# A change to a kernel

A Trainium2 kernel in Tile. Each change is traced through the code before it is run; then its result is given, and at the end why.

## The inputs

From the reference program:

~~~python
D_MODEL = 2048
BATCH = 1
SEQ = 256
DEPTH = 1
HEAD_DIM = 128
MIX_WIDTH = D_MODEL
FOURIER_WIDTH = MIX_WIDTH // 4
ATTN_WIDTH = MIX_WIDTH - FOURIER_WIDTH
N_Q_HEADS = ATTN_WIDTH // HEAD_DIM
GQA_GROUP = 3
N_KV_HEADS = N_Q_HEADS // GQA_GROUP
KV_WIDTH = N_KV_HEADS * HEAD_DIM
FOURIER_GROUP_DIM = 128
N_FOURIER_GROUPS = FOURIER_WIDTH // FOURIER_GROUP_DIM
IN_WIDTH = ATTN_WIDTH + 2 * KV_WIDTH + FOURIER_WIDTH
WINDOW = 128
BLOCK = 128
D_FF = ((8 * D_MODEL // 3 + 127) // 128) * 128
CONV_WIDTH = 3
EPS = 1e-6
NEG_INF = -1e30
kernel_name = "hybrid_window_gqa_fnet_convffn_block"
_drawn_inputs = setup_inputs
def setup_inputs(seed: int = 0) -> dict:
    key = jax.random.key(seed)
    ks = jax.random.split(key, 16)
    f32 = jnp.float32
    x = jax.random.normal(ks[0], (BATCH, SEQ, D_MODEL), f32)
    norm1_g = 1.0 + 0.02 * jax.random.normal(ks[1], (D_MODEL,), f32)
    w_in = jax.random.normal(ks[2], (D_MODEL, IN_WIDTH), f32) * D_MODEL ** -0.5
    sink = 0.5 * jax.random.normal(ks[3], (N_Q_HEADS,), f32)
    w_fourier = jax.random.normal(ks[4], (N_FOURIER_GROUPS, FOURIER_GROUP_DIM, FOURIER_GROUP_DIM), f32) * FOURIER_GROUP_DIM ** -0.5
    attn_out_g = 1.0 + 0.02 * jax.random.normal(ks[5], (ATTN_WIDTH,), f32)
    fourier_out_g = 1.0 + 0.02 * jax.random.normal(ks[6], (FOURIER_WIDTH,), f32)
    w_out = jax.random.normal(ks[7], (MIX_WIDTH, D_MODEL), f32) * MIX_WIDTH ** -0.5
    norm2_g = 1.0 + 0.02 * jax.random.normal(ks[8], (D_MODEL,), f32)
    w_up = jax.random.normal(ks[9], (D_MODEL, 2 * D_FF), f32) * D_MODEL ** -0.5
    dw_w = jax.random.normal(ks[10], (CONV_WIDTH, 1, D_FF), f32) * CONV_WIDTH ** -0.5
    dw_b = 0.02 * jax.random.normal(ks[11], (D_FF,), f32)
    w_down = jax.random.normal(ks[12], (D_FF, D_MODEL), f32) * D_FF ** -0.5
    normf_g = 1.0 + 0.02 * jax.random.normal(ks[13], (D_MODEL,), f32)
    return {"x": x, "norm1_g": norm1_g, "w_in": w_in, "sink": sink, "w_fourier": w_fourier,
            "attn_out_g": attn_out_g, "fourier_out_g": fourier_out_g, "w_out": w_out,
            "norm2_g": norm2_g, "w_up": w_up, "dw_w": dw_w, "dw_b": dw_b, "w_down": w_down,
            "normf_g": normf_g}
def setup_inputs(seed=0):
    import zlib
    import numpy as np
    out = dict(_drawn_inputs(seed))
    spreads = {}
    factors = {'attn_out_g': 4.24,
     'fourier_out_g': 7.13,
     'norm2_g': 4.707,
     'dw_b': 6.794,
     'normf_g': 2.775}
    for name, (base, spread) in spreads.items():
        noise = np.random.default_rng([zlib.crc32(name.encode()), seed]).standard_normal(out[name].shape)
        drawn = base * np.exp(spread * noise) if base else spread * noise
        out[name] = __import__('jax').numpy.asarray(drawn.astype(out[name].dtype))
    for name, factor in factors.items():
        out[name] = (out[name] * factor).astype(out[name].dtype)
    return out
~~~

## The kernel

This version passes the check below. Parts that the changes do not touch are left out, as marked.

~~~python
from contextlib import ExitStack
import concourse.bass as bass
import concourse.tile as tile
from concourse import mybir
from concourse._compat import with_exitstack
from concourse.masks import make_identity
F32 = mybir.dt.float32
F32R = mybir.dt.float32r
AF = mybir.ActivationFunctionType
ALU = mybir.AluOpType
P = 128
D = 2048
# ... lines 13 to 21 left out
DFF = 5504
NF = DFF // P
EPS = 1e-6
WINDOW = 128
FAR = 1e32
WARM = 7
U_HEAD, U_ROW = 16, 768
H = S // 2
N_POS = 3 * H
SHIFT = 16
PRODUCT_SHIFT = 28
V_G2, V_GA, V_GF, V_DW, V_DB, V_SINK = 0, 16, 28, 32, 161, 204
V_N = 216
class Joined:
    def __init__(self, a, b, n):
        self.parts, self.n = (a, b), n
    def __getitem__(self, key):
        s = key[1]
        if s.stop <= self.n:
            return self.parts[0][:, s]
        return self.parts[1][:, s.start - self.n : s.stop - self.n]
def slopes():
    def pow2(n):
        start = 2.0 ** (-8.0 / n)
        return [start ** (i + 1) for i in range(n)]
    return pow2(8) + pow2(16)[0::2][: NH - 8]
QK_ORDER = []
for _g in range(NKV):
    QK_ORDER += [("k", _g)] + [("q", _g * GQA + _i) for _i in range(GQA)]
FLIPS = range(NH - 1)
SOON = (NH - 3, NH - 2)
QK_FIRST = {n: (2, 2) if n in (8, 12) else (1, 0) for n in range(16)}
N_U, N_V, N_QK = 0, 4, 8
# ... lines 55 to 68 stand in the diff
            return (g, *divmod(j - first, n))
    return None
def ff_items():
    def ups(first, end):
        return [(kind, j) for j in range(first, end) for kind in ("gate", "val")]
    firsts = [first for first, _ in GROUPS] + [LATE[0], NF]
    items = ups(0, firsts[1])
# ... lines 76 to 82 stand in the diff
        assert not (todo["u"] or todo["s"]), (g, todo)
    return items + [("last", c) for c in range(4)]
@with_exitstack
def block_kernel(
    ctx: ExitStack,
    tc: tile.TileContext,
    x: bass.AP,
    w_u_x: bass.AP,
    vecs: bass.AP,
    wf: bass.AP,
    w_in: bass.AP,
    w_out: bass.AP,
    w_up: bass.AP,
    w_down_two: bass.AP,
    w_down: bass.AP,
    w_down_late: bass.AP,
    w_down_last: bass.AP,
    normf_g: bass.AP,
    c_pos: bass.AP,
    c_chan: bass.AP,
    c_rel: bass.AP,
    out: bass.AP,
):
    nc = tc.nc
    SL = slopes()
    ctx.enter_context(tc.manual_schedule())
    base = ctx.enter_context(tc.tile_pool(name="base", bufs=1))
    wp = ctx.enter_context(tc.tile_pool(name="wp", bufs=1))
    mm = ctx.enter_context(tc.tile_pool(name="mm", bufs=4, space=bass.MemoryType.PSUM))
    dn = ctx.enter_context(tc.tile_pool(name="dn", bufs=4, space=bass.MemoryType.PSUM))
    def f32(ap):
        return ap.bitcast(F32)
    def bank(pool, name):
        return pool.tile([P, 512], F32, tag=pool.name, name=name)
    units = [(w_u_x[i], 2048) for i in range(4)] + [(w_in[i], 2048) for i in range(20)]
    units += [(w_out[i], 2048) for i in range(16)]
    shifts = [(SHIFT, SHIFT)] * 8 + [(0, SHIFT)] * 16 + [(0, 0)] * 16
    n_front = len(units)
    items, up_index = ff_items(), {}
    for n, it in enumerate(items):
        if it[0] == "product":
            continue
        up_index[n] = len(units)
        if it[0] in ("gate", "val"):
            units.append((w_up[2 * it[1] + (it[0] == "val")], 2048))
# ... lines 128 to 134 stand in the diff
    RAW = 3
    raws, halves = {}, {}
    def load(i):
        if i < len(units) and i not in raws:
            src, n = units[i]
            raws[i] = wp.tile([P, 2048], F32, tag="raw", name=f"raw{i}", bufs=RAW)
            nc.sync.dma_start(raws[i][:, 0:n], src)
    def parts_of(i):
        halves[i] = tuple(
            wp.tile([P, 2176], F32R, tag=h, name=f"{h}{i}", bufs=3)[:, s : s + 2048]
            for h, s in zip(("hi", "lo"), shifts[i])
        )
        return halves[i]
    def split_high(i, o=0, n=2048, tiles=parts_of):
        if i >= len(units):
            return
        if i not in halves:
            tiles(i)
        s = slice(o, min(o + n, units[i][1]))
        nc.scalar.activation(halves[i][0][:, s], raws[i][:, s], AF.Copy)
    def split_low(i, o=0, n=2048, reload=True):
        if i >= len(units):
            return
        hi, lo = halves[i]
        s = slice(o, min(o + n, units[i][1]))
        nc.vector.tensor_tensor(lo[:, s], raws[i][:, s], f32(hi[:, s]), ALU.subtract)
        if s.stop == units[i][1] and reload:
            load(i + RAW)
            load_more(i + RAW)
    def split(i):
        split_high(i)
# ... lines 166 to 225 left out
    ps = bank(dn, "ps_warm")
    for _ in range(WARM):
# ... lines 228 to 235 left out
    def rstd_of(ssq, width, name, n=2, r=None):
        var = base.tile([P, n], F32, tag="var" + name, name="var" + name)
        nc.vector.tensor_scalar(var, ssq, 1.0 / width, EPS, ALU.mult, ALU.add)
        if r is None:
# ... lines 240 to 242 left out
    def row_ssq(parts, t, c, b, name):
        junk = wp.tile([P, 512], F32, tag="junk", name=f"junk{name}{c}{b}")
        nc.scalar.activation(
            junk, t[:, b, :], AF.Square, accum_out=parts[:, b, c : c + 1]
        )
    rows = ctx.enter_context(tc.tile_pool(name="rows", bufs=1, space=bass.MemoryType.DRAM))
# ... lines 249 to 265 left out
        return d
    def blocks_in(d, t):
        nc.sync.dma_start(t, d.rearrange("(s f) i q r -> (f i) s (q r)", f=4))
    def moving_weights(hi, lo, n, kk, act, b, ps, first, last, q0=0):
        for q, k in enumerate(kk, q0):
            ah = act(k)[:, b * P : (b + 1) * P]
            al = act(k)[:, S + b * P : S + (b + 1) * P]
            wh, wl = hi[:, q * n : (q + 1) * n], lo[:, q * n : (q + 1) * n]
            nc.tensor.matmul(ps, ah, wh, start=first and q == q0, stop=False)
            nc.tensor.matmul(ps, al, wh, start=False, stop=False)
            nc.tensor.matmul(
                ps, ah, wl, start=False, stop=last and q == q0 + len(kk) - 1
            )
    def still_weights(hi, lo, ps, kk, first=(0, 0)):
        todo = [list(kk), list(kk)]
        order = [(i, todo[i].pop(0)) for i in range(2) for _ in range(first[i])]
        while todo[0] or todo[1]:
            order += [(i, todo[i].pop(0)) for i in range(2) if todo[i]]
        for n, (i, k) in enumerate(order):
            x = slice(0, S if i else 2 * S)
            nc.tensor.matmul(
                ps[:, x], (hi, lo)[i][:, k * P : (k + 1) * P], hk(k)[:, x],
                start=n == 0 and k == 0, stop=n == len(order) - 1 and k == NK - 1,
            )
    def hk(k):
        return hT[k // 4][:, k % 4, :]
    def step(i, ahead=2):
        if i + ahead == n_front + 1:
            split_high(i + ahead)
# ... lines 295 to 303 stand in the diff
        run(before, i)
        work(*halves.pop(i))
        run(beside, i)
        step(i)
        run(behind, i)
    for c in range(4):
        t = base.tile([P, 4, 512], F32R, tag=f"hT{c}", name=f"hT{c}")
        hT.append(t)
    ps_u = [bank(mm, f"ps_u{b}") for b in range(2)]
    for k in range(NK):
        c, q = k // 4, k % 4
        if q == 0:
            hi, lo = (t.rearrange("p (k c) -> p k c", k=4) for t in parts_of(c))
        n = 1 if c < 2 else 2
        if k in (0, 2):
            nc.vector.tensor_copy(hi[:, q, :], u_part(k, 0, FW)[:, 0, :])
        split_scaled(hk(k), u_part(k, FW, S)[:, 0, :], g1[:, k : k + 1])
        if q % n == 0:
            w, h = u_part(k, 0, FW, n), hi[:, q : q + n, :]
            if k not in (0, 2):
                nc.scalar.activation(h, w, AF.Copy)
            nc.vector.tensor_tensor(lo[:, q : q + n, :], w, f32(h), ALU.subtract)
        if k < 4:
            for p, w in enumerate([hi, hi, lo]):
                for b in range(2):
                    o = p % 2 * S + b * P
                    nc.tensor.matmul(
                        ps_u[b], hk(k)[:, o : o + P], w[:, q, :],
                        start=k == 0 and p == 0, stop=False,
                    )
        else:
            for b in range(2):
                moving_weights(
                    *halves[c], 512, [k], hk, b, ps_u[b], False, k == NK - 1, q0=q
                )
        if q == 3:
            del halves[c]
# ... lines 341 to 371 left out
    def row_parts(name):
        return [
            ph.tile([P, 2, FW], F32R, tag=f"{name}_{p}", name=f"{name}_{p}")
# ... lines 375 to 385 left out
    def fold_back():
        t = folded.pop("turned")
# ... lines 388 to 392 left out
    def fold():
        back = folded.pop("back")
# ... lines 395 to 399 left out
    def fold_low():
        for q in range(2):
            nc.vector.tensor_tensor(u_lo[:, q, :], folded.pop(q), f32(u_hi[:, q, :]), ALU.subtract)
# ... lines 403 to 408 left out
    def token_row_in():
        row_in(held.pop("row"), r1b)
# ... lines 411 to 417 left out
    at(behind, 4, token_row_out)
    at(behind, 5, query_scales)
    at(behind, 6, fold)
    at(beside, 7, fold_low)
    cat = {}
    def feature_out(ps, slot, g, sq, first):
        t = cat_pool.tile([P, 512], F32R, tag="cat", name=f"cat{slot}")
        one = sq
        if not first:
            one = wp.tile([P, 512], F32, tag="junk", name=f"sq{slot}")[:, 0:S]
        nc.scalar.activation(one, ps, AF.Square)
        split_scaled(t, ps, g)
        cat[slot] = t
        if not first:
# ... lines 432 to 436 left out
        w = ph.tile([P, S], F32, tag="add", name=f"sums_{part}", bufs=2)
# ... lines 438 to 454 left out
    held = {}
    def fourier_positions():
# ... lines 457 to 459 left out
        cos, last, od, sin = pos[:, 0:H], pos[:, H : H + 1], pos[:, 2 * H - odd : 2 * H], pos[:, 2 * H :]
        nc.scalar.activation(pos_s[:, H:], cos, AF.Copy)
        nc.scalar.activation(pos_s[:, H - 1 : H], last, AF.Copy)
# ... lines 463 to 467 left out
        for src, (hi, lo) in (
            (chan, (chan_parts[:, 0, :], chan_parts[:, 1, :])), (wfs, wfs_parts)
        ):
            nc.vector.tensor_copy(hi, src)
            nc.vector.tensor_tensor(lo, src, f32(hi), ALU.subtract)
    def fourier_weights():
        for part in range(2):
            ps = held["g", part] = bank(dn, f"ps_g{part}")
# ... lines 476 to 480 left out
    def fourier_weights_out():
        for part in range(2):
            nc.scalar.activation(Gs[part], held.pop(("g", part)), AF.Copy)
    us = {}
    def fourier_rows(g):
        ps = held["f", g] = bank(dn, f"ps_f{g}")
# ... lines 487 to 497 left out
    def fourier_rows_out(g):
        ps = held.pop(("f", g))
# ... lines 500 to 508 left out
    def fourier_channels(g):
        ps = held["y", g] = bank(dn, f"ps_y{g}")
# ... lines 511 to 515 left out
    def fourier_channels_copy(g):
        h, ps = ph.tile([P, S], F32, tag="tmp", name=f"yh{g}", bufs=2), held.pop(("y", g))
# ... lines 518 to 523 left out
    def fourier_channels_join(g):
        h = held.pop(("h", g))
# ... lines 526 to 531 left out
    def fourier_channels_out(g):
        feature_out(held.pop(("y", g)), NH + g, vcol(V_GF + g), sq_f, g == 0)
# ... lines 534 to 542 left out
    at(before, 6, fourier_weights)
    at(beside, 6, fourier_weights_out)
    at(beside, 8, lambda: rows_out(v_hi, v_lo, ps_v))
    for g in range(NG):
        at(before, 9, fourier_rows, g)
        at(beside, 9 + g // 2, fourier_rows_out, g)
    at(behind, 8, distances)
    def fourier_channels_steps():
        for g in range(NG):
            i = 10 + g
            at(before, i, fourier_channels, g)
            at(beside, i, fourier_channels_copy, g)
            at(behind, i, fourier_channels_join, g)
            at(beside, i + 1, fourier_channels_out, g)
        at(behind, N_OUT + 1, total_scale, sq_f, "f", FW)
    ps_v = [bank(mm, f"ps_v{b}") for b in range(2)]
    for c in range(4):
        def work(hi, lo):
            for b in range(2):
                moving_weights(
# ... lines 563 to 567 left out
    def qk_out(kind, h, ps):
        tmp = ph.tile([P, S], F32, tag="tmp", name=f"tmp_{kind}{h}", bufs=2)
        nc.scalar.activation(tmp, ps[:, S : 2 * S], AF.Copy)
        add = ph.tile([P, S], F32, tag="add", name=f"add_{kind}{h}", bufs=2)
        nc.vector.tensor_tensor(add, ps[:, 0:S], tmp, ALU.add)
        if kind == "k":
            nc.vector.tensor_tensor(add, add, r1b, ALU.mult)
        st["add", kind, h] = add
    def qk_parts(kind, h):
        add = st.pop(("add", kind, h))
        t = ph.tile([P, 512], F32R, tag=f"{kind}T", name=f"{kind}T{h}", bufs=2)
        if kind == "k":
# ... lines 580 to 583 left out
        qk_sb[kind, h] = t
    def scores(h):
        ps = st["s", h] = bank(dn, f"ps_s{h}")
        qT, kT = qk_sb.pop(("q", h)), qk_sb["k", h // GQA]
# ... lines 588 to 596 left out
    def scores_out(h):
        ps = st.pop(("s", h))
# ... lines 599 to 628 left out
    def turn(h):
        ps = st["t", h] = bank(dn, f"ps_t{h}")
        sc = st.pop(("sc", h))[0]
# ... lines 632 to 638 left out
    def turn_out(h):
        ps = st.pop(("t", h))
# ... lines 641 to 647 left out
    def flip_out(h):
        sc = st.pop(("sc", h))[0]
# ... lines 650 to 652 left out
    def flip_in(h):
        t = ph.tile([P, 512], F32, tag="sc", name=f"flop{h}", bufs=4)
        t = st["t", h] = t.rearrange("p (s c) -> p s c", s=2)
        blocks_in(st.pop(("d", h)), t)
    def flip_parts(h):
        t = st.pop(("t", h)).rearrange("p s (q b j) -> p s b q j", q=4, b=2)
# ... lines 659 to 662 left out
        hi, lo = (x.rearrange("p (s b q j) -> p s b q j", s=2, b=2, q=4) for x in pt)
# ... lines 664 to 667 left out
    def values(h):
        g = h // GQA
        pt = st.pop(("p", h))
        ps = st["o", h] = bank(dn, f"ps_o{h}")
# ... lines 672 to 680 left out
    def values_out(h):
        feature_out(st.pop(("o", h))[:, 0:S], h, vcol(V_GA + h), sq_a, h == 0)
# ... lines 683 to 685 left out
    for i in range(N_QK, N_OUT + 8):
        heads = {i - s: h for (kind, h), s in slot_of.items() if kind == "q"}
        new = [kh for kh, s in slot_of.items() if i - s == 1]
        for n, h in sorted(heads.items()):
            if n == values_at(h):
                at(before, i, values, h)
        if 4 in heads and heads[4] not in FLIPS:
            at(before, i, turn, heads[4])
        if 2 in heads:
            at(before, i, scores, heads[2])
        for kind, h in new:
            at(beside, i, lambda k=kind, h=h: qk_out(k, h, st.pop(("ps", k, h))))
        for n, h in sorted(heads.items()):
            if n == values_at(h) - 1 and h in FLIPS:
                at(beside, i, flip_parts, h)
        for kind, h in new:
            at(beside, i, qk_parts, kind, h)
        for n, h in sorted(heads.items()):
# ... lines 704 to 713 left out
        if 2 in heads:
            at(behind, i, exps, heads[2])
    fourier_channels_steps()
    for n, (kind, h) in enumerate(QK_ORDER):
        def work(hi, lo):
            ps = st["ps", kind, h] = bank(mm, f"ps_{kind}{h}")
# ... lines 720 to 723 left out
    added = set()
# ... lines 725 to 750 left out
    def flip_x_in(c):
        t = turned_tiles(c)[1]
        t = st["x", c] = t.rearrange("p (k c) -> p k c", k=4)
        blocks_in(st.pop(("d", "x")), t)
    def flip_x_parts(c):
        x = st.pop(("x", c)).rearrange("p k (q b j) -> p k b q j", q=4, b=2)
# ... lines 757 to 768 left out
        hT2.append(t)
    at(behind, N_OUT + 5, total_scale, sq_a, "a", AW)
    ps_a = {}
    for n, (c, kq) in enumerate(OUT_ORDER):
        i = N_OUT + n
        def work(hi, lo):
            if kq == 0:
                ps_a[c] = [bank(mm, f"ps_a{c}{b}") for b in range(2)]
            if kq == 3:
                ps_a[c, "f"] = [bank(dn, f"ps_ff{c}{b}") for b in range(2)]
            ps = ps_a[c] if kq < 3 else ps_a[c, "f"]
            for b in range(2):
                moving_weights(
                    hi, lo, 512, range(4 * kq, 4 * kq + 4), cat.get, b, ps[b],
# ... lines 783 to 785 left out
        if kq >= 2:
            part = "a" if kq == 2 else "f"
            ps = ps_a[c] if kq < 3 else ps_a[c, "f"]
            last = c in added
# ... lines 790 to 793 left out
            at(behind if (c, kq) == (0, 2) else beside, i + 1, out_add, c, part, ps)
            if last:
                at(behind, i + 1, out_sums, c)
                at(behind, i + 1, flip_x_out, c)
# ... lines 798 to 800 left out
    assert not (before or beside or behind), (before, beside, behind)
    fp = ctx.enter_context(tc.tile_pool(name="fp", bufs=2))
    hT[:] = hT2
    r2b = fp.tile([P, S], F32, tag="r2b", name="r2b", bufs=1)
    parts = {}
    gate_out, sums_of, act = {}, {}, {}
    def own_tiles(i):
        halves[i] = tuple(
            fp.tile([P, 2048], F32R, tag="rawd", name=f"{h}{i}") for h in ("hi", "lo")
        )
    def shifted_tiles(i):
        own_tiles(i)
        hi, lo = halves[i]
        end = fp.tile([P, S], F32R, tag="cv", name=f"lo_end{i}")
        n = (NK - 1) * P
        halves[i] = hi, Joined(lo[:, SHIFT : SHIFT + n], end[:, SHIFT : SHIFT + P], n)
    def scaled_sum(ps, name):
        tmp = fp.tile([P, S], F32, tag="ftmp", name=f"ft_{name}")
        nc.scalar.activation(tmp, ps[:, S : 2 * S], AF.Copy)
        add = fp.tile([P, S], F32, tag="fadd", name=f"fa_{name}", bufs=3)
        nc.vector.tensor_tensor(add, ps[:, 0:S], tmp, ALU.add)
        nc.vector.tensor_tensor(add, add, r2b, ALU.mult)
        sums_of[name] = add
    def gate_conv(j):
        ga = sums_of.pop(f"g{j}")
        w = [vcol(V_DW + 3 * j + i) for i in range(3)]
        cv = fp.tile([P, S], F32, tag="cv", name=f"cv{j}")
        nc.scalar.activation(cv, ga, AF.Identity, bias=vcol(V_DB + j), scale=w[1])
        nc.vector.scalar_tensor_tensor(
            cv[:, 1:S], ga[:, 0 : S - 1], w[0], cv[:, 1:S], ALU.mult, ALU.add
        )
        nc.vector.scalar_tensor_tensor(
            cv[:, 0 : S - 1], ga[:, 1:S], w[2], cv[:, 0 : S - 1], ALU.mult, ALU.add
        )
        gate_out[j] = cv
    def gate_gelu(j):
        cv = gate_out[j]
        nc.scalar.activation(cv, cv, AF.Gelu)
    def val_mult(j):
        va, ge = sums_of.pop(f"v{j}"), gate_out.pop(j)
        if j >= LATE[0]:
            q = j - LATE[0]
            if q % 2 == 0:
                tag = ("va", "va", "op_P1", "op_N5")[q // 2]
                act["pair"] = fp.tile(
                    [P, 2, 512], F32R, tag=tag, name=f"act_{j}", bufs=3 if tag == "va" else 1
                )
            nc.vector.tensor_tensor(va, va, ge, ALU.mult)
            sums_of[j] = va
            act[j] = act["pair"][:, q % 2, :]
            return
        g, half, q = group_of(j)
# ... lines 853 to 860 stand in the diff
    PLACE.update({"N5": (1, 1), "P6": (0, 0), "P7": (0, 1), "N3": (1, 0)})
    def block_of(g, name):
# ... lines 863 to 868 stand in the diff
        nc.scalar.activation(o[:, 0], a, AF.Copy)
# ... lines 870 to 875 stand in the diff
            tt(a11, a10, a11, ALU.subtract)
            tt(a10, a00, a10, ALU.subtract)
        else:
            tt(a00, a11, a00, ALU.subtract)
            tt(a01, a00, a01, ALU.add)
    ring, ring_tiles = [(g, c, w) for g in range(len(GROUPS)) for c in range(2) for w in "abdc"], {}
    ring_next = [0]
    def weights_of(g, c, w):
        n = c * 4 + "abcd".index(w)
        return w_down_two[n] if g == 0 else w_down[8 * (g - 1) + n]
    def ring_tile(g, tag, name, bufs):
        t = fp.tile([P, 2048], F32, tag=tag, name=name, bufs=bufs)
        return t[:, 0 : 512 * GROUPS[g][1]]
    def ring_load():
        if ring_next[0] < len(ring):
            key = ring[ring_next[0]]
            ring_next[0] += 1
            ring_tiles[key] = ring_tile(key[0], "rawd", "rawd%d%d%s" % key, 2)
            nc.sync.dma_start(ring_tiles[key], weights_of(*key))
    pending = []
    def split_product(g, c, p):
        raw = {w: ring_tiles.get((g, c, w)) for w in "abcd"}
        x = ring_tiles["x"]
        src = {"P1": raw["a"], "N3": raw["d"], "P7": raw["b"], "P2": raw["c"]}.get(p, x)
        hi, lo = (
            wp.tile([P, 2176], F32R, tag=h, name=f"{h}_{p}_{g}{c}", bufs=3)[
                :, PRODUCT_SHIFT : PRODUCT_SHIFT + 512 * GROUPS[g][1]
            ]
            for h in ("hi", "lo")
        )
        halves["product", g, c, p] = (hi, lo)
        nc.scalar.activation(hi, src, AF.Copy)
        nc.vector.tensor_tensor(lo, src, f32(hi), ALU.subtract)
        if p in ("P1", "P7", "N3", "P2"):
            ring_load()
        elif p == "N5":
            nc.gpsimd.dma_start(x, weights_of(g, c, "d"), accum_op=ALU.add)
        elif p == "P6":
            nc.gpsimd.dma_start(x, weights_of(g, c, "c"), accum_op=ALU.add)
        elif p == "N4" and (g, c) != (len(GROUPS) - 1, 1):
            pending.append(lambda: first_sums(g + c, 1 - c))
# ... lines 917 to 921 left out
    def split_item(n):
        if n >= len(items):
            return
        it = items[n]
        if n in up_index:
            split(up_index[n])
            if pending:
                pending.pop(0)()
        else:
            while pending:
                pending.pop(0)()
            split_product(*it[1:])
    def ff_step(n):
        run(beside, n)
        split_item(n + 2)
        run(behind, n)
    def up_posts(n, kind, j, ps):
        if kind == "gate":
            at(beside, n + 1, scaled_sum, ps, f"g{j}")
            at(beside, n + 2, gate_conv, j)
            at(behind, n + 2, gate_gelu, j)
        else:
            at(beside, n + 1, scaled_sum, ps, f"v{j}")
            at(beside, n + 2, val_mult, j)
            if j + 1 in [first + 2 * n for first, n in GROUPS]:
                g = group_of(j)[0]
                at(behind, n + 1, operand, g, "P1")
                at(behind, n + 2, operand, g, "N4")
                at(behind, n + 3, operand_sums, g, 0)
                at(behind, n + 4, operand, g, "P7")
                at(behind, n + 4, operand, g, "P2")
                at(behind, n + 5, operand_sums, g, 1)
                at(behind, n + 5, operand, g, "N5")
                at(behind, n + 6, operand, g, "N3")
                at(behind, n + 7, operand, g, "P6")
            if j >= LATE[0]:
                at(behind, n + 2, act_parts, j)
    held = {(c, p): bank(dn, f"ps_{p}_{c}") for c in range(2) for p in ("P1", "N5")}
    Z = {
        (c, p): fp.tile([P, 512], F32, tag=f"z_{p}{c}", name=f"z_{p}{c}", bufs=1)
        for c in range(2)
        for p in ("P6", "P7")
# ... lines 964 to 969 stand in the diff
                nc.scalar.activation(z, ps, AF.Copy)
            else:
                tt(z, ps, z, ALU.add)
        else:
            n, t = {"P2": (0, 0), "N3": (1, 0), "N4": (0, 1)}[p]
# ... lines 975 to 980 stand in the diff
        if step == 0:
            tt(u, p1, u, ALU.add)
            tt(x00, p1, x00, ALU.add)
            w = st["w", c] = wp.tile([P, 512], F32, tag="junk", name=f"sum01_{c}")
            tt(w, n5, u, ALU.subtract)
        elif step == 1:
            tt(u, u, p7, ALU.add)
            tt(x01, x01, st["w", c], ALU.add)
            tt(x10, x10, u, ALU.add)
        else:
            w = st.pop(("w", c))
            tt(w, w, p7, ALU.subtract)
            tt(x11, x11, w, ALU.add)
    def by_parts(ps, o, hi, lo, n, first, last):
        for p in range(n):
            s = slice(p * 512, (p + 1) * 512)
            nc.tensor.matmul(ps, o[:, 0, p, :], hi[:, s], start=first and p == 0, stop=False)
# ... lines 998 to 1004 stand in the diff
    def first_squares(b):
        nc.vector.tensor_scalar(ssq3[:, b, 3:4], ssq3[:, b, 0:1], EPS, None, ALU.add)
    ready = {(c, b): xs[c][:, b, :] for c in range(4) for b in range(2)}
    def by_factors(c, b, y=None, engine=nc.vector):
# ... lines 1009 to 1015 stand in the diff
            k = c if c < 3 else 4
            junk = wp.tile([P, 512], F32, tag="junk", name=f"junkc{c}{b}")
            nc.scalar.activation(
                junk[:, 0:n], xb, AF.Square, scale=D**-0.5, accum_out=ssq3[:, b, k : k + 1]
            )
    def add_squares(b, o, n, v0, k):
        x, v = xs[3][:, b, o : o + n], ssq3[:, b, k : k + 1]
        nc.vector.tensor_tensor_reduce(Z[0, "P6"][:, 0:n], x, x, 1.0 / D, v0, ALU.mult, ALU.add, v)
        return v
    def other_squares(b, v):
        nc.vector.tensor_scalar(
            v, v, ssq3[:, b, 1:2], ssq3[:, b, 2:3], ALU.add, ALU.add
        )
        return v
    def last_scale(b, v):
        r = base.tile([P, 1], F32, tag=f"rstd3{b}", name=f"rstd3{b}")
        nc.gpsimd.tensor_tensor(r, v, half_pow[:, 0:1], ALU.pow)
        return r
    def scaled(c, b, r, o=0, n=512, engine="vector", queue=nc.sync):
        y = ready[c, b][:, o : o + n]
        k = c * 512 + o
        if c == 3:
            gf = gfb[:, k : k + n]
            nc.vector.scalar_tensor_tensor(y, y, r, gf, ALU.mult, ALU.mult)
        elif engine == "vector":
            nc.vector.tensor_scalar(y, y, r, None, ALU.mult)
        else:
            nc.scalar.activation(y, y, AF.Copy, scale=r)
        queue.dma_start(out[b * P : (b + 1) * P, k : k + n], y)
    def last_out_post(c, part, ps):
        i = n_front + 2
        out_add(c, part, ps)
        flip_x_out(c)
        for o, n in ((0, 512), (512, 1536)):
            split_low(i - 1, o, n)
        out_sums(c)
        split_high(i)
        split_low(i, 0, 1024)
        tot2 = base.tile([P, 2], F32, tag="tot2", name="tot2")
        nc.vector.tensor_reduce(tot2, ssq2, mybir.AxisListType.X, ALU.add)
        rstd_of(tot2, D, "2", r=r2b[:, 0:2])
        split_low(i, 1024, 1024, reload=False)
        row = row_out(r2b, "2")
        flip_x_in(c)
        row_in(row, r2b)
        load(i + RAW)
    OPEN = 4
    opening, joined = [], {}
    nc.gpsimd.memset(r2b[:, 0:32], 1.0)
    for q in range(OPEN):
        kind, j = items[q]
        ps = bank(mm, f"ps_{kind}{j}")
        opening.append((ps, *halves.pop(n_front + q)))
        still_weights(*opening[q][1:], ps, range(12))
        if q == 0:
            last_out_post(*last_out)
        if q == 1:
            i = up_index[3]
            split_high(i, tiles=shifted_tiles)
            for o, n in ((0, 2048 - P), (2048 - P, P)):
                split_low(i, o, n)
    flip_x_parts(3)
    hT[:] = hT2
    for q, (ps, hi, lo) in enumerate(opening):
        still_weights(hi, lo, ps, range(12, NK))
        if q == 0:
            scaled_sum(ps, "g0")
            for o in (0, 1024):
                split_high(up_index[OPEN], o, 1024)
                split_low(up_index[OPEN], o, 1024)
    split_item(OPEN + 1)
    at(beside, 4, scaled_sum, opening[1][0], "v0")
    at(beside, 4, gate_conv, 0)
    at(behind, 4, gate_gelu, 0)
    at(beside, 5, scaled_sum, opening[2][0], "g1")
    at(beside, 5, val_mult, 0)
    at(beside, 5, gate_conv, 1)
    at(behind, 5, gate_gelu, 1)
    at(beside, 5, scaled_sum, opening[3][0], "v1")
    at(beside, 6, val_mult, 1)
    for n, it in enumerate(items):
        if n < OPEN:
            continue
        if it[0] == "last":
            break
        if n in (4, 5):
            ring_load()
        if n == 6:
            pending.append(lambda: first_sums(0, 0))
        if it[0] in ("gate", "val"):
            kind, j = it
            ps = bank(mm, f"ps_{kind}{j}")
            still_weights(*halves.pop(up_index[n]), ps, range(NK))
            ff_step(n)
            up_posts(n, kind, j, ps)
            continue
# ... lines 1112 to 1117 stand in the diff
                ps = joined[c, p] = bank(mm, f"ps_{p}{g}{c}")
                by_parts(ps, parts[p], *halves.pop(it), GROUPS[g][1], True, False)
            else:
                ps = bank(mm, f"ps_{p}{g}{c}")
                by_parts(ps, parts[p], *halves.pop(it), GROUPS[g][1], True, True)
                at(beside, n + 1, product_out, g, c, p, ps)
            if end and p == ("N4", "P6")[c]:
                for q in range(3):
                    at(behind, n + 1 + (1 + c) * q, shared_out, c, q)
        else:
            kind, c = it
            hi, lo = halves.pop(up_index[n])
# ... lines 1130 to 1158 stand in the diff
    split_low(i + 2)
    last_product(0, 0)
    first_squares(0)
    by_factors(0, 0, engine=nc.gpsimd)
    for c in (1, 2):
        last_product(c, 0)
        by_factors(c, 0, engine=nc.gpsimd)
    last_product(3, 0)
    v = add_squares(0, 0, 512, ssq3[:, 0, 3:4], 4)
    r3 = last_scale(0, other_squares(0, v))
    last_product(0, 1)
    scaled(3, 0, r3)
    for c in range(3):
        scaled(c, 0, r3, engine="scalar")
    first_squares(1)
    last_product(1, 1)
    by_factors(0, 1)
    by_factors(1, 1, Z[1, "P6"])
    last_product(2, 1)
    by_factors(2, 1, Z[1, "P7"])
    last_product(3, 1, 0, 256)
    v, most = base.tile([P, 1], F32, tag="most31", name="most31"), ssq3[:, 1, 3:4]
    for k in (1, 2, 4):
        nc.gpsimd.tensor_tensor(v, most, ssq3[:, 1, k : k + 1], ALU.add)
        most = v
    last_product(3, 1, 256, 256)
    r3 = last_scale(1, add_squares(1, 256, 256, v, 0))
    scaled(2, 1, r3, 0, 256)
    scaled(0, 1, r3, engine="scalar")
# ... lines 1188 to 1193 stand in the diff
    x = f(inp["x"]).reshape(2, P, D)
    def tiles(v):
        return f(v).reshape(-1, P).T
    def moving(w, cols):
        return f(w[:, cols]).reshape(-1, 4, P, cols.stop - cols.start).transpose(
            0, 2, 1, 3
        ).reshape(-1, P, 4 * (cols.stop - cols.start))
    def still(w, c0):
        return f(w[:, c0 : c0 + P]).reshape(-1, P, P).transpose(1, 0, 2).reshape(1, P, -1)
    w_in = np.asarray(inp["w_in"])
    u_cols = slice(AW + 2 * NKV * HD, AW + 2 * NKV * HD + FW)
    by_k = [f(w_in[:, u_cols]).reshape(NK, P, FW), x.reshape(S, NK, P).transpose(1, 2, 0)]
    u_x = np.concatenate(by_k, axis=2).reshape(4, 4, P, U_ROW).transpose(0, 2, 1, 3)
    g1 = np.broadcast_to(tiles(inp["norm1_g"]), (4, P, U_HEAD))
    u_x = np.concatenate([g1, u_x.reshape(4, P, -1)], axis=2)
    start = {"q": 0, "k": AW}
    kv = NKV * HD
    win = np.concatenate(
        [moving(w_in, slice(AW + kv, AW + 2 * kv))]
        + [still(w_in, start[t] + h * HD) for t, h in QK_ORDER]
    )
    w_out = np.asarray(inp["w_out"])
    wout = np.concatenate(
        [moving(w_out, slice(c * 512, (c + 1) * 512))[k : k + 1] for c, k in OUT_ORDER]
    )
    w_up = np.asarray(inp["w_up"])
    wup = np.concatenate(
        [still(w_up, o + j * P) for j in range(NF) for o in (0, DFF)]
    )
    w_dn = np.asarray(inp["w_down"])
    def rows_by(tiles, cols):
        w = f(w_dn[tiles[0] * P : (tiles[-1] + 1) * P, cols : cols + 512])
        return w.reshape(len(tiles), P, 512).transpose(1, 0, 2).reshape(P, -1)
    downs = [
        rows_by(range(k, k + m), c + n)
        for first, m in GROUPS
        for c in (0, 512)
        for k in (first, first + m)
        for n in (0, 1024)
    ]
    late = [rows_by(LATE, 512 * c) for c in range(4)]
    dw = f(inp["dw_w"]).reshape(3, NF, P).transpose(2, 1, 0).reshape(P, 3 * NF)
    sink = np.broadcast_to(f(inp["sink"])[None, :], (P, NH))
    vecs = np.concatenate(
        [tiles(inp["norm2_g"]), tiles(inp["attn_out_g"]),
         tiles(inp["fourier_out_g"]), dw, tiles(inp["dw_b"]), sink], axis=1,
    )
    t = np.arange(S)
    ang = 2.0 * np.pi * ((t[:, None] * t[None, :]) % S) / S
    near, k = ang[:H], np.r_[np.arange(0, H, 2), np.arange(1, H, 2), H]
    even = (k % 2 == 0) * 1.0
    c_pos = np.zeros((P, N_POS))
    c_pos[:, 0 : H + 1] = np.cos(near[:, k])
    c_pos[0, 0 : H + 1] = even
    c_pos[0, 2 * H - H // 2 : 2 * H] = 1.0
    c_pos[1:, 2 * H + 1 :] = np.sin(near[1:, 1:H])
    k = np.arange(P)
    ang = 2.0 * np.pi * ((k[:, None] * k[None, :]) % P) / P
    c_chan = np.concatenate([np.cos(ang), -np.sin(ang)], axis=1) / np.sqrt(S * P)
    dist = np.abs(t[:, None] - t[None, :]).astype(np.float64)
    c_rel = np.where(dist <= WINDOW, dist, FAR).reshape(2, P, S).transpose(1, 0, 2)
    return {
        "x": np.ascontiguousarray(x.transpose(1, 0, 2)),
        "w_u_x": np.ascontiguousarray(u_x),
        "vecs": np.ascontiguousarray(vecs),
        "wf": np.ascontiguousarray(f(inp["w_fourier"]).transpose(1, 0, 2).reshape(P, FW)),
        "w_in": win,
        "w_out": wout,
        "w_up": wup,
        "w_down_two": np.stack(downs[:8]),
        "w_down": np.stack(downs[8:]),
        "w_down_late": np.stack(late),
        "w_down_last": np.stack([rows_by(LAST, 512 * c) for c in range(4)]),
        "normf_g": f(inp["normf_g"]),
        "c_pos": np.ascontiguousarray(c_pos, dtype=np.float32),
        "c_chan": np.ascontiguousarray(c_chan, dtype=np.float32),
        "c_rel": np.ascontiguousarray(c_rel.reshape(P, 2 * S), dtype=np.float32),
    }
def kernel(**inputs):
    import concourse.bacc as bacc
    from concourse.bass_utils import run_bass_kernel_spmd
    nc = bacc.Bacc("TRN2", target_bir_lowering=False, num_devices=1)
    arrays, args = {}, []
    for name, a in _layout(inputs).items():
        arrays[f"in_{name}"] = a
        args.append(nc.dram_tensor(f"in_{name}", a.shape, F32, kind="ExternalInput").ap())
    args.append(nc.dram_tensor("out_y", (S, D), F32, kind="ExternalOutput").ap())
    with tile.TileContext(nc) as tc:
        block_kernel(tc, *args)
    r = run_bass_kernel_spmd(nc, [arrays], core_ids=[0])
    return r.results[0]["out_y"].reshape(1, S, D)
~~~

## The check

Each version is built for the chip and then run in the instruction-level simulator with its race detector on. The run must end, and the outputs must be finite and agree with the reference within bounds. A version can fail by a data race, a semaphore race, a deadlock, NaN or inf, wrong values, a read of memory that it has not written, or a refusal by the build. The simulator fills memory that was never written with NaN and refuses most reads of bytes that still belong to an earlier tile. Tile gives a tile its slot at its first write; tiles of one tag take their slots in the order in which the code first writes them, while other ready work may be reordered; a deadlock over slots is found when the kernel is built.

## Change 1, to the kernel above

~~~diff
--- before.py
+++ after.py
@@ -55,14 +55,32 @@
 N_OUT = N_QK + len(QK_ORDER)
 OUT_ORDER = [(0, 0), (1, 0), (0, 1), (1, 1), (0, 3), (0, 2), (1, 3), (1, 2)]
 OUT_ORDER += [(c, k) for c in (2, 3) for k in range(4)]
-GROUPS = [(0, 2), (4, 4), (12, 4), (20, 4), (28, 4)]
-LATE = list(range(36, 40))
+GROUPS = [(0, 3), (6, 4), (14, 4), (22, 4), (30, 4)]
+LATE = list(range(38, 40))
 LAST = list(range(40, NF))
 PRODUCTS = [
     ["P1", "P7", "N5", "N3", "P6", "P2", "N4"], ["P1", "N5", "P7", "N3", "P6", "P2", "N4"]
 ]
+LAST_PRODUCTS = [
+    ["N5", "P7", "P1", "P6", "P2", "N3", "N4"],
+    ["P1", "N5", "N3", "P7", "P6", "P2", "N4"],
+]
+MOVES = {
+    ('act_parts', 36): -3, ('act_parts', 37): 4, ('act_parts', 38): 8, ('act_parts', 40): 3,
+    ('act_parts', 41): 1, ('act_parts', 42): 4, ('down_out', 0): 1, ('down_out', 1): 2,
+    ('down_out', 2): 6, ('down_out', 3): -1, ('gate_conv', 36): -2, ('gate_conv', 39): -1,
+    ('gate_conv', 41): -1, ('gate_conv', 42): 2, ('gate_gelu', 36): 2, ('gate_gelu', 38): 4,
+    ('gate_gelu', 40): 3, ('gate_gelu', 41): 3, ('gate_gelu', 42): 2, ('operand', 4, 'N3'): 7,
+    ('operand', 4, 'N5'): -4, ('operand', 4, 'P1'): 3, ('operand', 4, 'P2'): -2,
+    ('operand_sums', 4, 1): 3, ('product_out', 4, 0, 'N4'): 2, ('product_out', 4, 0, 'P2'): 3,
+    ('product_out', 4, 0, 'P6'): 7, ('product_out', 4, 0, 'P7'): 2, ('product_out', 4, 1, 'N3'): 4,
+    ('product_out', 4, 1, 'N4'): -1, ('product_out', 4, 1, 'P2'): 1, ('scaled_sum', 'g42'): 2,
+    ('scaled_sum', 'v36'): 1, ('scaled_sum', 'v37'): 2, ('scaled_sum', 'v39'): 1,
+    ('scaled_sum', 'v41'): 1, ('scaled_sum', 'v42'): 1, ('shared_out', 0, 1): 2,
+    ('shared_out', 0, 2): 2, ('shared_out', 1, 2): 1, ('val_mult', 38): 6,
+}
 PATTERNS = ["uuu" + "su" * 13 + "s"] * (len(GROUPS) - 1)
-PATTERNS += ["uuu" + "su" * 6 + "sdu" + "ssu" * 2 + "suuss" + "ddd"]
+PATTERNS += ["uuussususssussdususssususddd"]
 def group_of(j):
     for g, (first, n) in enumerate(GROUPS):
         if j < first + 2 * n:
@@ -76,7 +94,7 @@
     for g, pattern in enumerate(PATTERNS):
         todo = {
             "u": ups(firsts[g + 1], firsts[g + 2]),
-            "s": [("product", g, c, p) for c in range(2) for p in PRODUCTS[c]],
+            "s": [("product", g, c, p) for c in range(2) for p in (LAST_PRODUCTS if g == len(GROUPS) - 1 else PRODUCTS)[c]],
             "d": [("down", c) for c in range(4)],
         }
         items += [todo[c].pop(0) for c in pattern]
@@ -128,7 +146,7 @@
             shifts.append((0, SHIFT))
             continue
         elif it[0] == "down":
-            units.append((w_down_late[it[1]], 2048))
+            units.append((w_down_late[it[1]], 512 * len(LATE)))
         else:
             units.append((w_down_last[it[1]], 512 * len(LAST)))
         shifts.append((0, 0))
@@ -295,9 +313,19 @@
         else:
             split(i + ahead)
     before, beside, behind = {}, {}, {}
+    done = set()
     def at(when, i, f, *a):
+        if MOVES and (when is beside or when is behind) and i > 0:
+            key = (f.__name__, *(x for x in a if isinstance(x, (int, str))))
+            if key in MOVES:
+                s = 2 * i + (when is behind) + MOVES[key]
+                when, i = (beside, behind)[s % 2], s // 2
+                assert s >= at.slot, (key, s, at.slot)
         when.setdefault(i, []).append((f, a))
+    at.slot = 0
     def run(when, i):
+        if when is not before:
+            at.slot = 2 * i + (when is behind) + 1
         for f, a in when.pop(i, []):
             f(*a)
     def unit(i, work):
@@ -853,8 +881,13 @@
         if q == 0:
             parts[g, half] = fp.tile([P, 4, S], F32, tag="va", name=f"va{g}k{half}", bufs=3)
         nc.vector.tensor_tensor(parts[g, half][:, q, :], va, ge, ALU.mult)
+        done.add(("val", j))
+        first, m = GROUPS[g]
+        if all(("val", k) in done for k in range(first + half * m, first + half * m + m)):
+            done.add(("half", g, half))
     def act_parts(j):
         t, va = act[j], sums_of.pop(j)
+        done.add(("act", j))
         nc.scalar.activation(t[:, 0:S], va, AF.Copy)
         nc.vector.tensor_tensor(t[:, S : 2 * S], va, f32(t[:, 0:S]), ALU.subtract)
     PLACE = {"P1": (0, 0), "P2": (1, 0), "N4": (1, 1)}
@@ -863,6 +896,12 @@
         k, t = PLACE[name]
         return parts[g, k][:, 0 : GROUPS[g][1], t * P : (t + 1) * P]
     def operand(g, name):
+        need = {"P1": 0, "N4": 1, "P7": (0,), "P2": 1, "N5": (0,), "N3": (1,), "P6": (1,)}[name]
+        if isinstance(need, tuple):
+            assert ("sums", g, need[0]) in done
+        else:
+            assert ("half", g, need) in done
+        done.add(("op", g, name))
         o = fp.tile([P, 2, 4, P], F32R, tag=f"op_{name}", name=f"op_{name}", bufs=1)
         o = o[:, :, 0 : GROUPS[g][1], :]
         a = block_of(g, name)
@@ -870,6 +909,11 @@
         nc.vector.tensor_tensor(o[:, 1], a, f32(o[:, 0]), ALU.subtract)
         parts[name] = o
     def operand_sums(g, half):
+        if half == 0:
+            assert {("op", g, "P1"), ("op", g, "N4")} <= done
+        else:
+            assert ("sums", g, 0) in done and ("op", g, "P2") in done
+        done.add(("sums", g, half))
         a00, a10, a01, a11 = (block_of(g, n) for n in ("P1", "P7", "P2", "N4"))
         tt = nc.vector.tensor_tensor
         if half == 0:
@@ -964,6 +1008,7 @@
     }
     def product_out(g, c, p, ps):
         tt = nc.vector.tensor_tensor
+        done.add(("out", g, c, p))
         if p in ("P6", "P7"):
             z = Z[c, p]
             if g == 0:
@@ -975,6 +1020,10 @@
             xb = xs[2 * n + c][:, t, :]
             tt(xb, ps, xb, ALU.add)
     def shared_out(c, step):
+        g = len(GROUPS) - 1
+        assert {("out", g, c, "P6"), ("out", g, c, "P7"), ("mm", c, "P1"), ("mm", c, "N5")} <= done
+        assert step == 0 or ("shared", c, step - 1) in done
+        done.add(("shared", c, step))
         p1, n5, u, p7 = held[c, "P1"], held[c, "N5"], Z[c, "P6"], Z[c, "P7"]
         x00, x10, x01, x11 = (xs[2 * n + c][:, t, :] for n in range(2) for t in range(2))
         tt = nc.vector.tensor_tensor
@@ -998,7 +1047,7 @@
             nc.tensor.matmul(ps, o[:, 1, p, :], hi[:, s], start=False, stop=False)
             nc.tensor.matmul(ps, o[:, 0, p, :], lo[:, s], start=False, stop=last and p == n - 1)
     def down_out(c, pss):
-        for b in range(2):
+        for b in range(c == 3, 2):
             xb = xs[c][:, b, :]
             nc.vector.tensor_tensor(xb, pss[b], xb, ALU.add)
     ssq3 = base.tile([P, 2, 32], F32, tag="ssq3", name="ssq3")
@@ -1009,7 +1058,11 @@
         x = ready[c, b]
         y = ready[c, b] = x if y is None else y
         engine.tensor_tensor(y, x, gfb[:, c * 512 : (c + 1) * 512], ALU.mult)
+    def fused(c, p):
+        return p in ("P2", "N4")
     def last_post(c, b, ps, o=0, n=512):
+        assert ("shared", c % 2, b + c // 2) in done
+        assert all(("out", len(GROUPS) - 1, c % 2, p) in done for p in ("P2", "N3", "N4") if not fused(c % 2, p))
         xb = xs[c][:, b, o : o + n]
         nc.vector.tensor_tensor(xb, ps, xb, ALU.add)
         if o + n < 512 or c < 3:
@@ -1112,6 +1165,9 @@
         if it[0] == "product":
             kind, g, c, p = it
             end = g == len(GROUPS) - 1
+            assert ("op", g, p) in done
+            if end:
+                done.add(("mm", c, p))
             if (c, p) in held:
                 by_parts(held[c, p], parts[p], *halves.pop(it), GROUPS[g][1], g == 0, end)
             elif end and p in ("P2", "N4"):
@@ -1130,29 +1186,38 @@
             if c < 2:
                 ps = [joined.pop((c, p)) for p in ("P2", "N4")]
             else:
-                ps = [bank(mm, f"ps_l{c}{b}") for b in range(2)]
+                ps = [bank(dn, f"ps_l{c}{b}") for b in range(2)]
+                joined.update({(c, b): ps[b] for b in range(4 - c)})
+            assert all(("act", k) in done for k in LATE)
             for b in range(2):
-                moving_weights(hi, lo, 512, LATE, act.get, b, ps[b], c >= 2, True)
-            at(beside, n + 1, down_out, c, ps)
+                moving_weights(hi, lo, 512, LATE, act.get, b, ps[b], c >= 2, (c, b) not in joined)
+            if c != 2:
+                at(beside, n + 1, down_out, c, ps)
             if c == 1:
                 gfb = fp.tile([P, D], F32, tag="sumw", name="gfb", bufs=1)
                 nc.gpsimd.dma_start(gfb, normf_g.partition_broadcast(P))
         ff_step(n)
     i = up_index[n]
+    assert all(("act", k) in done for k in LAST[:-1])
     def last_product(c, b, o=0, n=512):
         hi, lo = halves[i + c]
-        ps = bank(dn, f"ps_e{c}{b}{o}")[:, 0:n]
+        apart = (c, b) not in joined
+        ps = bank(mm, f"ps_e{c}{b}{o}")[:, 0:n] if apart else joined[c, b]
         for q, k in enumerate(LAST):
             w = slice(q * 512 + o, q * 512 + o + n)
             ah, al = (act[k][:, p * S + b * P : p * S + (b + 1) * P] for p in range(2))
             end = q == len(LAST) - 1
-            nc.tensor.matmul(ps, ah, hi[:, w], start=q == 0, stop=False)
+            nc.tensor.matmul(ps, ah, hi[:, w], start=apart and q == 0, stop=False)
             nc.tensor.matmul(ps, al, hi[:, w], start=False, stop=False)
             nc.tensor.matmul(ps, ah, lo[:, w], start=False, stop=end)
         if (c, b) == (0, 0):
             n0 = items.index(("last", 0))
             run(beside, n0)
             split(i + 3)
+            run(behind, n0)
+        elif b == 0:
+            n0 = items.index(("last", c))
+            run(beside, n0)
             run(behind, n0)
         last_post(c, b, ps, o, n)
     split_high(i + 2, tiles=own_tiles)
@@ -1188,6 +1253,7 @@
     scaled(2, 1, r3, 256, 256)
     scaled(1, 1, r3, engine="scalar", queue=nc.scalar)
     scaled(3, 1, r3)
+    assert not (before or beside or behind), (before, beside, behind)
 def _layout(inp):
     import numpy as np
     f = lambda a: np.ascontiguousarray(np.asarray(a), dtype=np.float32)
~~~

### Trace

1. Hunks in order.
- `GROUPS`: group 0 holds 3 tiles per half, and the later groups start at 6, 14, 22, 30. `LATE` = [38, 39]. New `LAST_PRODUCTS`, `MOVES` and last pattern.
- `ff_items`: group 4 takes `LAST_PRODUCTS`.
- "down" units are 1024 wide.
- `at`/`run`: posts shifted by `MOVES`, with a slot assert.
- `done` bookkeeping and asserts in `val_mult`, `act_parts`, `operand`, `operand_sums`, `product_out`, `shared_out`, `last_post`.
- `down_out` skips b=0 for c=3.
- `ps_l` banks move from `mm` to `dn`, recorded in `joined`. `last_product` uses `mm` or continues a joined bank.
- `run` at ("last", c) for b==0, and a final empty assert.

2. Item numbers. Opening ups(0,6) fills 0-11. Patterns 0-3 hold 30 items each (16 u, 14 s), so pattern 4 starts at 132. It needs 10 u, 14 s, 4 d. The string "uuu s su su ss su ss d u su ss su su s ddd" gives:
132 g38, 133 v38, 134 g39, 135 N5c0, 136 P7c0, 137 v39, 138 P1c0, 139 g40, 140 P6c0, 141 P2c0, 142 N3c0, 143 v40, 144 N4c0, 145 d0, 146 g41, 147 P1c1, 148 v41, 149 N5c1, 150 N3c1, 151 P7c1, 152 g42, 153 P6c1, 154 v42, 155 P2c1, 156 N4c1, 157 d1, 158 d2, 159 d3, 160-163 last.
That is 10 u, 14 s, 4 d. Pattern 3 starts at 102 and its u's lie at 102, 103, 104, 106, ..., 130, so v36=126, g37=128, v37=130. A slot is 2i for beside and 2i+1 for behind. Item n posts with `at.slot` at most 2n+2.

3. Do group 4's operands exist before their products? From v37 (n=130, at.slot 262): scaled_sum v37 262+2=264, val_mult 37 at 264, after it in list order. P1 263+3=266, N4 265, sums0 267, P7 269, P2 269-2=267, sums1 271+3=274, N5 271-4=267 (listed after sums0), N3 273+7=280, P6 275. Item m sees slots up to 2m-1: N5@135 and P7@136 see 269, P1@138, P6@140, P2@141, N3@142 sees 283 ≥ 280, N4@144. All asserts hold.
In `operand_sums`, half 0 rewrites a11 and a10 after P1 and N4 are split. Half 1 rewrites a00 and a01 after P2. N5 (a11) and P7 (a10) follow sums0, N3 and P6 follow sums1, as required.

4. Gate/value chains.
- g38: sum 266, conv 268, gelu 273. v38: sum 268, val_mult 276, act_parts 279.
- g39: sum 270, conv 271, gelu 273. v39: sum 277, mult 278, parts 279.
- g40: sum 280, conv 282, gelu 286. v40: sum 289, mult 290, parts 294.
- g41: sum 294, conv 295, gelu 300. v41: sum 299, mult 300 (gelu was posted first), parts 302.
- g42: sum 308, conv 310, gelu 311. v42: sum 311, mult 312, parts 317.
- g36 (n=124): sum 250, conv 250 after it, gelu 255. v36: sum 255, mult 256.
d0@145 needs act 38 and 39, done at 279. Gelu precedes each multiply.

5. Do the `fadd` (bufs 3) and `cv` (bufs 2) slots deadlock? `fadd` order: v37 264, g38 266, v38 268, g39 270, v39 277, g40 280, v40 289, g41 294, v41 299, g42 308, v42 311. Releases: v37 264, g38 268, v38 279, g39 271, v39 279, g40 282, v40 294, g41 295, v41 302. At most two are live (v38 and v39 at 277). `cv`: cv38 268-276, cv39 271-278, cv40 282-290, cv41 295-300. cv37 is released at 264. At most two are live.

6. "va" tag (bufs 3): va4k0, va4k1, then the pair for j=38 written at 279 in the third slot, whose group 3 tile is long read. The pair for j=40 is written at 294 and needs va4k0, last read by N5 at 267. j=42 has q=4 and takes tag "op_P1" (bufs 1), written at 317. The previous op_P1 tile is last read by P1c1@147, earlier, so the slot is free.

7. `mm` (4 banks) in pattern 4, as allocation item with release slot:
- g38 266, v38 268, g39 270, P7c0@136 276, v39@137 277, g40@139 280.
- P6c0@140 282+7=289, P2c0@141 joined, N3c0@142 286, v40@143 289.
- At 143 the live banks are P6, P2, N3, v40 (four). N3's release at 286 comes after v40's matmuls, and v40 needed only the fourth bank.
- N4c0@144 needs N3's bank, released at 286 ≤ 287.
- d0@145 allocates nothing. `down_out` 0 runs at 293.
- g41@146 sees P6 and v40 freed at 289, with P2 and N4 live: three banks. It is released at 294.
- v41@148 299, N3c1@150 306, P7c1@151 304, g42@152 308, P6c1@153 308, v42@154 311, P2c1@155, N4c1@156.
- `down_out` 1 runs at 318.
The count never passes four.

8. `dn` holds four `held` banks. d2@158 needs two, d3@159 two more. shared_out c0 is posted at N4c0@144: step0 291, step1 295, step2 297. N5 and P1 are read only in step 0. product_out P6c0 289 and P7c0 276 come earlier, so the assert holds. c1 is posted at P6c1@153: step0 309 (after product_out at 308), step1 313, step2 317+1=318. All `held` reads end by 309, before d2 (sees 315). `junk` (`sum01_1`) lives 309-318, and no `last_post` junk is written before 320. `sum01_0` is released at 297.

9. Joined accumulation. c=2 joins (2,0) and (2,1) through `range(2)`, and c=3 joins (3,0). These start with `c >= 2`, leave stop False, and `last_product` continues with `start=apart and q == 0` False. The Trainium skill page "PSUM — Partial Sum Buffer" states that a matmul without first_mm adds where the bit is set. Each group owns a whole bank and nothing clears it in between. (2,0), (2,1) and (3,0) are called full width, so the unsliced `joined[c, b]` matches n=512. (3,1) is stopped in d3 and added by `down_out` with `range(1, 2)` at 320-1=319 ≥ at.slot 318, in `ff_step(159)`. Its two halves then take fresh `mm` banks. Each late term is counted once. For c<2 the keys (c,b) are absent from `joined`, so stop is True.

10. Tail. All posts land at or before slot 319: `down_out` 1 at 318, act 42 at 317, shared at 318. The final assert is therefore met. `last_post` needs shared steps b+c//2 ≤ 2 and out N3 for both c (286, 306). P2 and N4 are `fused`. After 319 `mm` is free for `ps_e`.

11. Shapes. Group 0 uses 3 of 4 rows in va and op tiles, and ring width 1536 matches `rows_by(range(k, k+3))`. 28+1536 ≤ 2176. `w_down_late` is 1024 wide, and `moving_weights` over two tiles reads columns 0-1023, exactly what `split_high` wrote under `min(o + n, units[i][1])`. No tile grows. The opening now runs to item 11. `first_sums(0,0)` is queued at n=6 and the first product comes at 15. The body of `first_sums` is left out. Earlier groups keep their relative offsets, since their keys are not in `MOVES`.

12. Weighing. No assert fails, no slot ring overflows, and each term is added once. The riskiest new access is the continued accumulation into the `dn` banks, closed by `start=apart and q == 0` together with `range(c == 3, 2)`. The version is expected to pass.

Verdict before the run: it passes the check (chance of passing: 85 in 100).

### Result

The version passed the check. It also gave the right result on a Trainium2 chip.

## Why change 1 passed

A near version deadlocked:

~~~text
DeadlockException: Deadlock detected!
Tile junkc00_8221 (needed by I-8222, InstActivation from kernel.py::1050) is waiting for a slot of tag 'junk' of pool 'wp' (bufs=1); all of that tag's slots are held by sum01_1_8176.
Tile ps_e110_8292 (needed by I-8293, InstMatmult from kernel.py::1172) is waiting for a slot of tag 'dn' of pool 'dn' (bufs=4); all of that tag's slots are held by ps_e010_8270, ps_e100_8225, ps_e200_8239, ps_e300_8255.
If the tiles on a line above must be live at the same time, raise bufs= for their tag or give some of them another tag.
  line 1307, in kernel: with tile.TileContext(nc) as tc:
~~~

From that version to this one (the hunks that bear on the fault; 11 others are left out):

~~~diff
--- before.py
+++ after.py
@@ -56,14 +56,30 @@
 OUT_ORDER = [(0, 0), (1, 0), (0, 1), (1, 1), (0, 3), (0, 2), (1, 3), (1, 2)]
 OUT_ORDER += [(c, k) for c in (2, 3) for k in range(4)]
-GROUPS = [(0, 4), (8, 4), (16, 4), (24, 4), (32, 4)]
+GROUPS = [(0, 3), (6, 4), (14, 4), (22, 4), (30, 4)]
+LATE = list(range(38, 40))
 LAST = list(range(40, NF))
-GFB_AT = (len(GROUPS) - 1, 1, "N4")
 PRODUCTS = [
     ["P1", "P7", "N5", "N3", "P6", "P2", "N4"], ["P1", "N5", "P7", "N3", "P6", "P2", "N4"]
 ]
-LAST_PRODUCTS = PRODUCTS
-MOVES = {}
+LAST_PRODUCTS = [
+    ["N5", "P7", "P1", "P6", "P2", "N3", "N4"],
+    ["P1", "N5", "N3", "P7", "P6", "P2", "N4"],
+]
+MOVES = {
+    ('act_parts', 36): -3, ('act_parts', 37): 4, ('act_parts', 38): 8, ('act_parts', 40): 3,
+    ('act_parts', 41): 1, ('act_parts', 42): 4, ('down_out', 0): 1, ('down_out', 1): 2,
+    ('down_out', 2): 6, ('down_out', 3): -1, ('gate_conv', 36): -2, ('gate_conv', 39): -1,
+    ('gate_conv', 41): -1, ('gate_conv', 42): 2, ('gate_gelu', 36): 2, ('gate_gelu', 38): 4,
+    ('gate_gelu', 40): 3, ('gate_gelu', 41): 3, ('gate_gelu', 42): 2, ('operand', 4, 'N3'): 7,
+    ('operand', 4, 'N5'): -4, ('operand', 4, 'P1'): 3, ('operand', 4, 'P2'): -2,
+    ('operand_sums', 4, 1): 3, ('product_out', 4, 0, 'N4'): 2, ('product_out', 4, 0, 'P2'): 3,
+    ('product_out', 4, 0, 'P6'): 7, ('product_out', 4, 0, 'P7'): 2, ('product_out', 4, 1, 'N3'): 4,
+    ('product_out', 4, 1, 'N4'): -1, ('product_out', 4, 1, 'P2'): 1, ('scaled_sum', 'g42'): 2,
+    ('scaled_sum', 'v36'): 1, ('scaled_sum', 'v37'): 2, ('scaled_sum', 'v39'): 1,
+    ('scaled_sum', 'v41'): 1, ('scaled_sum', 'v42'): 1, ('shared_out', 0, 1): 2,
+    ('shared_out', 0, 2): 2, ('shared_out', 1, 2): 1, ('val_mult', 38): 6,
+}
 PATTERNS = ["uuu" + "su" * 13 + "s"] * (len(GROUPS) - 1)
-PATTERNS += ["uuu" + "su" * 3 + "s" * 11]
+PATTERNS += ["uuussususssussdususssususddd"]
 def group_of(j):
     for g, (first, n) in enumerate(GROUPS):
@@ -80,4 +96,5 @@
             "u": ups(firsts[g + 1], firsts[g + 2]),
             "s": [("product", g, c, p) for c in range(2) for p in (LAST_PRODUCTS if g == len(GROUPS) - 1 else PRODUCTS)[c]],
+            "d": [("down", c) for c in range(4)],
         }
         items += [todo[c].pop(0) for c in pattern]
@@ -1157,5 +1181,18 @@
                 for q in range(3):
                     at(behind, n + 1 + (1 + c) * q, shared_out, c, q)
-            if (g, c, p) == GFB_AT:
+        else:
+            kind, c = it
+            hi, lo = halves.pop(up_index[n])
+            if c < 2:
+                ps = [joined.pop((c, p)) for p in ("P2", "N4")]
+            else:
+                ps = [bank(dn, f"ps_l{c}{b}") for b in range(2)]
+                joined.update({(c, b): ps[b] for b in range(4 - c)})
+            assert all(("act", k) in done for k in LATE)
+            for b in range(2):
+                moving_weights(hi, lo, 512, LATE, act.get, b, ps[b], c >= 2, (c, b) not in joined)
+            if c != 2:
+                at(beside, n + 1, down_out, c, ps)
+            if c == 1:
                 gfb = fp.tile([P, D], F32, tag="sumw", name="gfb", bufs=1)
                 nc.gpsimd.dma_start(gfb, normf_g.partition_broadcast(P))
@@ -1165,10 +1202,11 @@
     def last_product(c, b, o=0, n=512):
         hi, lo = halves[i + c]
-        ps = bank(dn, f"ps_e{c}{b}{o}")[:, 0:n]
+        apart = (c, b) not in joined
+        ps = bank(mm, f"ps_e{c}{b}{o}")[:, 0:n] if apart else joined[c, b]
         for q, k in enumerate(LAST):
             w = slice(q * 512 + o, q * 512 + o + n)
             ah, al = (act[k][:, p * S + b * P : p * S + (b + 1) * P] for p in range(2))
             end = q == len(LAST) - 1
-            nc.tensor.matmul(ps, ah, hi[:, w], start=q == 0, stop=False)
+            nc.tensor.matmul(ps, ah, hi[:, w], start=apart and q == 0, stop=False)
             nc.tensor.matmul(ps, al, hi[:, w], start=False, stop=False)
             nc.tensor.matmul(ps, ah, lo[:, w], start=False, stop=end)
~~~

The tightest place is tag `junk` in `wp`, which has one slot. `shared_out` step 0 takes it as `sum01_1`, and step 2 reads it last. The rule comes from the message and the code: that read must come before `last_post` writes `junkc00`.

`at(behind, n + 1 + (1 + c) * q, shared_out, c, q)` puts step 2 for c=1 five items after that column's P6. In the near version the pattern ends in `"s" * 11`, so only P2 and N4 follow P6. Step 2 falls on `("last", 2)`, after `last_product(0, 0)` has asked for `junkc00`. That is the first line of the message. The cycle likely closes through `first_squares(0)`, which waits on VectorE for that activation's `ssq3` sum and stands ahead of step 2. The `dn` line likely follows from it: VectorE never reads `ps_e100`, `ps_e200`, `ps_e300` or `ps_e010`, so `ps_e110` gets no bank. That build gave no program.

In this version the pattern ends in `ddd`. P6 for c=1 is item 152, and seven items follow before `("last", 0)` at 160. Steps 0 to 2 run at slots 307, 311 and 316, the last after the move `('shared_out', 1, 2): 1`. The slot is free before any `last_post`. In the starting kernel seven items also followed that P6, and step 2 ran on the first item of its trailing `"ddd"`.

The trace in hindsight. Step 8's `junk` check decided it, on wrong numbers.
- Step 2, "145 d0 … 153 P6c1": truly 145 P1c1, 146 d0, 147 g41, 148 N5c1, 149 v41, 152 P6c1, 153 g42, 154 P2c1, 155 v42.
- Step 4, "g41: sum 294", "parts 317": 296, 319. All g41 to v42 slots are two later. "v40: sum 289": 288, since `MOVES` has no key `('scaled_sum', 'v40')`; steps 5 and 7 repeat the 289.
- Step 5, "g41 295, v41 302": 297, 304.
- Step 6, "last read by N5 at 267": P6 at 275. "written at 317": 319.
- Step 7, "runs at 293": 295. "P6c1@153 308": 152, 306.
- Step 8, "lives 309-318": 307-316.
- Step 10, "act 42 at 317, shared at 318": 319, 316.

The conclusions survive. Step 11 rested on the unprinted `first_sums`; the passed check and the chip run settle it.

To carry over. When a change reorders items or shifts deferred posts, expand the pattern string letter by letter. Then, for each one-slot tag, check that the holder's last read is issued before the next tile's first write.
